# A change to a kernel

A Trainium2 kernel in raw Bass. Each change is traced through the code before it is run; then its result is given, and at the end why.

## The inputs

From the reference program:

~~~python
D_MODEL = 2048
BATCH = 1
SEQ = 1024
DEPTH = 2
CHUNK = 64
Q_BLOCK = 128
N_A_LAYERS = DEPTH // 2
N_B_LAYERS = DEPTH - N_A_LAYERS
MLA_HEADS = 16
MLA_NOPE = 128
MLA_ROPE = 64
MLA_V = 128
Q_RANK = 512
KV_RANK = 512
MLA_WIDTH = MLA_HEADS * MLA_V
MLA_IN = Q_RANK + KV_RANK + MLA_ROPE + MLA_WIDTH
ROPE_THETA = 10000.0
SW_HEADS = 32
SW_KV_HEADS = 4
SW_HEAD_DIM = 64
SW_WIDTH = SW_HEADS * SW_HEAD_DIM
WINDOW = 128
WIN_CHUNKS = WINDOW // CHUNK
ALIBI_MAX_EXP = 8.0
EPS = 1e-6
NEG = -1e30
kernel_name = "yoco_mla_swa_sink_hybrid"
_drawn_inputs = setup_inputs
def setup_inputs(seed: int = 0) -> dict:
    key = jax.random.key(seed)
    ks = jax.random.split(key, 24)
    f32 = jnp.float32
    def w(k, shape, fan_in):
        return jax.random.normal(k, shape, f32) * (fan_in ** -0.5)
    def gain(k, shape):
        return 1.0 + 0.02 * jax.random.normal(k, shape, f32)
    nA, nB = N_A_LAYERS, N_B_LAYERS
    return {
        "x": jax.random.normal(ks[0], (BATCH, SEQ, D_MODEL), f32),
        "a_norm_g": gain(ks[1], (nA, D_MODEL)),
        "a_w_in": w(ks[2], (nA, D_MODEL, MLA_IN), D_MODEL),
        "a_q_norm_g": gain(ks[3], (nA, Q_RANK)),
        "a_w_uq": w(ks[4], (nA, Q_RANK, MLA_HEADS * (MLA_NOPE + MLA_ROPE)), Q_RANK),
        "a_kv_norm_g": gain(ks[5], (nA, KV_RANK)),
        "a_w_ukv": w(ks[6], (nA, KV_RANK, MLA_HEADS * (MLA_NOPE + MLA_V)), KV_RANK),
        "a_qn_g": gain(ks[7], (nA, MLA_NOPE)),
        "a_qr_g": gain(ks[8], (nA, MLA_ROPE)),
        "a_kn_g": gain(ks[9], (nA, MLA_NOPE)),
        "a_kr_g": gain(ks[10], (nA, MLA_ROPE)),
        "a_w_o": w(ks[11], (nA, MLA_WIDTH, D_MODEL), MLA_WIDTH),
        "kv_norm_g": gain(ks[12], (D_MODEL,)),
        "w_kv": w(ks[13], (D_MODEL, 2 * SW_KV_HEADS * SW_HEAD_DIM), D_MODEL),
        "k_norm_g": gain(ks[14], (SW_HEAD_DIM,)),
        "b_norm_g": gain(ks[15], (nB, D_MODEL)),
        "b_w_in": w(ks[16], (nB, D_MODEL, 2 * SW_WIDTH), D_MODEL),
        "b_q_norm_g": gain(ks[17], (nB, SW_HEAD_DIM)),
        "b_sinks": 0.5 * jax.random.normal(ks[18], (nB, SW_HEADS), f32),
        "b_w_o": w(ks[19], (nB, SW_WIDTH, D_MODEL), SW_WIDTH),
    }
def setup_inputs(seed=0):
    import zlib
    import numpy as np
    out = dict(_drawn_inputs(seed))
    spreads = {}
    factors = {'a_norm_g': 8.0,
     'a_q_norm_g': 8.0,
     'a_kv_norm_g': 8.0,
     'a_qn_g': 8.0,
     'a_qr_g': 8.0,
     'a_kn_g': 8.0,
     'a_kr_g': 8.0,
     'kv_norm_g': 8.0,
     'k_norm_g': 8.0,
     'b_norm_g': 8.0,
     'b_q_norm_g': 8.0,
     'b_sinks': 5.718}
    for name, (base, spread) in spreads.items():
        noise = np.random.default_rng([zlib.crc32(name.encode()), seed]).standard_normal(out[name].shape)
        drawn = base * np.exp(spread * noise) if base else spread * noise
        out[name] = __import__('jax').numpy.asarray(drawn.astype(out[name].dtype))
    for name, factor in factors.items():
        out[name] = (out[name] * factor).astype(out[name].dtype)
    return out
~~~

## The kernel

This version passes the check below. Parts that the changes do not touch are left out, as marked.

~~~python
from contextlib import ExitStack
import concourse.bass as bass
from concourse import mybir
F32 = mybir.dt.float32
F32R = mybir.dt.float32r
ALU = mybir.AluOpType
ACT = mybir.ActivationFunctionType
AX = mybir.AxisListType
P = 128
D = 2048
TOK = 1024
NT = TOK // P
BANK = 512
# ... lines 14 to 16 left out
HEADS, NOPE, ROPE, VDIM = 16, 128, 64, 128
QW = NOPE + ROPE
KVW = NOPE + VDIM
GATE_COL = 2 * RANK + ROPE
SCALE_A = float(QW) ** -0.5
SWH, SWKV, SWD, CHUNK = 32, 4, 64, 64
# ... lines 23 to 28 left out
SUB = BANK // P
# ... lines 30 to 34 left out
    first = 0
    for n, run in enumerate(runs):
        count = run["count"]
# ... lines 38 to 40 left out
        after = (runs[n + 1], 0, first + count) if n + 1 < len(runs) else None
# ... lines 42 to 53 left out
    runs = ()
# ... lines 55 to 57 left out
        kt, runs = self.KT, self.runs
# ... lines 59 to 246 left out
        self.summed = sem(f"{name}_summed")
# ... lines 248 to 278 left out
        self.sums = sb("sums", [P, sums])
        self.squared = sem("squared")
        self.summed = sem("summed")
# ... lines 282 to 293 left out
        for _source, squares, _target, sums, _factors in sets:
            nc.vector.tensor_reduce(sums, squares, AX.X, ALU.add).then_inc(self.summed, 1)
        for n, (source, _squares, _target, sums, _factors) in enumerate(sets):
# ... lines 297 to 304 left out
def spread(x, width):
    return x.unsqueeze(len(x.shape)).to_broadcast([*x.shape, width])
# ... lines 307 to 313 left out
        self.products = sem("products")
# ... lines 315 to 319 left out
        nc, half = self.nc, ROPE // 2
# ... lines 321 to 331 left out
        nc, half = self.nc, ROPE // 2
# ... lines 333 to 351 left out
        self.runs = [
            dict(kind="c", width=BANK, count=1, weight=part(0, BANK), gain=gain, swap=True, waits_left=True),
            dict(kind="c", width=BANK, count=1, weight=part(RANK, BANK), gain=gain, swap=True),
            dict(kind="k_r", width=ROPE, count=1, weight=part(2 * RANK, ROPE), gain=gain),
            dict(kind="gate", width=BANK, count=D // BANK, weight=part(GATE_COL, BANK), gain=gain),
        ]
# ... lines 358 to 471 left out
        both = lambda x: x[:, :].rearrange("p (n t) -> p n t", n=2)
# ... lines 473 to 502 left out
        self.runs = [run("q", 0, 1, waits_left=True, **q), run("q", 1, self.PAIRS - 1, **q),
                     run("kv", 0, 1, waits_left=True, **kv), run("kv", 1, self.PAIRS - 1, **kv)]
# ... lines 505 to 524 left out
        half = 2 * NT
# ... lines 526 to 529 left out
        found = []
# ... lines 531 to 547 left out
        kind = run["kind"]
        act.wait_ge(self.out_stored, j * 32 + 16)
        columns = slice(0, QW if kind == "q" else NOPE)
# ... lines 551 to 561 left out
        kind = run["kind"]
# ... lines 563 to 589 left out
        self.runs = [run(0, 1, waits_left=True), run(1, D // BANK - 1)]
# ... lines 591 to 650 left out
        self.runs = [run("kv", io["w_kv"], 0, 1, keep["kv_norm_gain"], waits_left=True),
                     run("q", io["b_w_in"], 0, D // BANK, keep["b_norm_gain"]),
                     run("gate", io["b_w_in"], D, D // BANK, keep["b_norm_gain"])]
# ... lines 654 to 679 left out
        io, kind = self.io, run["kind"]
# ... lines 681 to 685 left out
        half = BANK // 2
# ... lines 687 to 695 left out
class LatentAttention:
    PREPS = 6
    def __init__(self, io, keep):
        self.io, self.keep = io, keep
    def build(self, nc):
        io, keep = self.io, self.keep
        with ExitStack() as ctx:
            sb = lambda n, s, d=F32: ctx.enter_context(nc.sbuf_tensor(f"mla_{n}", s, d))
            ps = lambda n, s: ctx.enter_context(nc.psum_tensor(f"mla_{n}", s, F32))
# ... lines 705 to 718 left out
            neg_max = sb("neg_max", [P, NT])
# ... lines 720 to 726 left out
            og_t = sb("og_t", [P, TOK])
# ... lines 728 to 730 left out
            turn = ps("turn", [P, BANK])
            edge_made = sem("edge_made")
            gain_made = sem("gain_made")
            raw_loaded, gate_loaded = ([sem(f"{n}{b}") for b in range(2)] for n in ("raw_loaded", "gate_loaded"))
# ... lines 735 to 737 left out
            turn_free = sem("turn_free")
# ... lines 739 to 746 left out
            summed = sem("summed")
            inverted = sem("inverted")
            second_taken = sem("second_taken")
            o_taken = sem("o_taken")
            gated = sem("gated")
# ... lines 752 to 776 left out
            def step(h, b, t, lag):
                if t >= lag:
                    return None if known(h, HEADS) else (h, b, t - lag)
                return None if known(h, 0) else (h - 1, 1 - b, NT + t - lag)
# ... lines 781 to 816 left out
            def _(pe):
# ... lines 818 to 822 left out
                def prepare(h, b, u):
                    if u == 0:
                        pe.wait_ge(raw_loaded[b], (h - b) * 24 + 48)
                    tiles = range(u % 2 * SUB, u % 2 * SUB + SUB)
                    raw = kv_raw[b] if u >= 4 else q_raw[b]
                    first = NOPE if u in (2, 3) else 0
                    turn_four(prep_use(h, u), [raw[:, t, first:first + P] for t in tiles])
# ... lines 830 to 848 left out
                def turn_probs(h, t):
                    pe.wait_ge(exped, h * NT + (t + 3))
                    for n in range(2 if wide(t) else 1):
                        pe.wait_ge(p_free[n], h * NT + (t + 1) if n == 0 else h * SUB + (t - SUB + 1))
                        for m in range(n * SUB, min(n * SUB + SUB, t + 1)):
                            last = nc.tensor.transpose(turned[n][:, (m - n * SUB) * P:(m - n * SUB + 1) * P],
                                                       probs[t % 4][:, m * P:(m + 1) * P], ident[:, :])
                        last.then_inc(p_full[n], 1)
# ... lines 857 to 871 left out
                def turn_output(h, b, half):
                    pe.wait_ge(gated, h * NT + (half * SUB + SUB + 2))
                    turn_four(output_use(h, half), [og[b][:, t, :] for t in range(half * SUB, half * SUB + SUB)])
# ... lines 875 to 893 left out
                def body(h, b):
                    for t in range(NT):
                        slot(h, b, t)
                def after(h, b):
                    for t in range(3):
                        slot(h, b, t)
# ... lines 900 to 903 left out
            def _(act):
# ... lines 905 to 907 left out
                def prepare(h, b, u):
                    cols = slice(u % 2 * BANK, u % 2 * BANK + BANK)
                    to, scale = ((qn_hi[b], q_gain_scaled[:, :]), (qr[b], 1.0), (kn_hi[b], k_gain[:, :]))[u // 2]
                    split_hi(prep_use(h, u), prep_hi(h, u), to[:, cols], scale)
                def exp(h, t):
                    act.wait_ge(maxed, h * NT + (t + 1))
                    w = (t + 1) * P
                    nc.scalar.activation(probs[t % 4][:, 0:w], scores[t % 2][:, 0:w], ACT.Exp,
                                         bias=neg_max[:, t:t + 1], accum_out=row_sum[:, t:t + 1]).then_inc(exped, 1)
                def split_probs(h, t):
                    act.wait_ge(summed, h * NT + (t + 1))
                    for n in range(2 if wide(t) else 1):
                        tiles = slice(n * SUB, min(n * SUB + SUB, t + 1))
                        act.wait_ge(p_full[n], h * NT + (t + 1) if n == 0 else h * SUB + (t - SUB + 1))
                        w = (tiles.stop - tiles.start) * P
                        nc.scalar.activation(pt_hi[t % 2][:, tiles, :].rearrange("p a c -> p (a c)"),
                                             turned[n][:, 0:w], ACT.Copy).then_inc(p_hi[n], 1)
                def take_second(h, t):
                    act.wait_ge(summed, h * NT + (t + 3))
                    act.wait_ge(inverted, h * NT + (t + 1))
                    nc.scalar.activation(second[t % 2][:, :], out[:, VDIM:2 * VDIM], ACT.Copy,
                                         scale=inverse[:, t:t + 1]).then_inc(second_taken, 1)
# ... lines 930 to 934 left out
                def slot(h, b, t):
                    if step(h, b, t, 2):
                        at, _, tile = step(h, b, t, 2)
# ... lines 938 to 940 left out
                    if step(h, b, t, 3):
                        at, _, tile = step(h, b, t, 3)
# ... lines 943 to 945 left out
                def body(h, b):
                    for t in range(NT):
                        slot(h, b, t)
                def after(h, b):
                    for t in range(3):
                        slot(h, b, t)
                head_loop(act, body, after)
            @block.vector
            def _(dve):
# ... lines 955 to 961 left out
                def prepare(h, b, u):
                    cols = slice(u % 2 * BANK, u % 2 * BANK + BANK)
                    if u in (2, 3):
                        low = qr[b][ROPE:P, cols]
                        split_lo(prep_hi(h, u), low, low.bitcast(F32), None, rows=slice(ROPE, P))
                    else:
                        hi, lo, scale = (qn_hi[b], qn_lo[b], q_gain_scaled) if u < 2 else (kn_hi[b], kn_lo[b], k_gain)
                        split_lo(prep_hi(h, u), lo[:, cols], hi[:, cols].bitcast(F32), scale[:, :])
                def find_max(h, t):
                    dve.wait_ge(scored, h * NT + (t + 1))
                    nc.vector.tensor_reduce(neg_max[:, t:t + 1], scores[t % 2][:, 0:(t + 1) * P], AX.X, ALU.max,
                                            negate=True).then_inc(maxed, 1)
                def split_probs(h, t):
                    dve.wait_ge(exped, h * NT + (t + 3))
                    nc.vector.reciprocal(inverse[:, t:t + 1], row_sum[:, t:t + 1]).then_inc(inverted, 1)
                    for n in range(2 if wide(t) else 1):
# ... lines 978 to 980 left out
                        flat = lambda x: x[:, tiles, :].rearrange("p a c -> p (a c)")
                        nc.vector.tensor_tensor(flat(pt_lo[t % 2]), turned[n][:, 0:w], flat(pt_hi[t % 2]).bitcast(F32),
                                                ALU.subtract).then_inc(p_free[n], 1)
                def take_output(h, t):
                    dve.wait_ge(second_taken, h * NT + (t + 1))
                    dve.wait_ge(gated, h * NT + (t + 1))
                    nc.vector.scalar_tensor_tensor(out=o[t % 2][:, :], in0=out[:, 0:VDIM], scalar=inverse[:, t:t + 1],
                                                   in1=second[t % 2][:, :], op0=ALU.mult, op1=ALU.add)\
                        .then_inc(o_taken, 1)
                def take_turned(h, half):
                    if half == 0:
                        dve.wait_ge(stored, h * 16 + 16)
                    dve.wait_ge(turn_full, output_use(h, half) + 1)
                    nc.vector.tensor_copy(og_t[:, half * BANK:(half + 1) * BANK], turn[:, :]).then_inc(turn_free, 1)
# ... lines 995 to 1001 left out
                def slot(h, b, t):
                    if not known(h, HEADS):
                        find_max(h, t)
                    if step(h, b, t, 2):
                        at, _, tile = step(h, b, t, 2)
                        split_probs(at, tile)
                    if step(h, b, t, 3):
                        at, _, tile = step(h, b, t, 3)
# ... lines 1010 to 1015 left out
                def body(h, b):
                    for t in range(NT):
                        slot(h, b, t)
                def after(h, b):
                    for t in range(3):
                        slot(h, b, t)
# ... lines 1022 to 1025 left out
            def _(pool):
# ... lines 1027 to 1042 left out
                def apply_gate(h, b, t):
                    if t == 0:
                        pool.wait_ge(gate_loaded[b], (h - b) * 8 + 16)
                    pool.wait_ge(o_taken, h * NT + (t + 2))
                    nc.gpsimd.tensor_tensor(og[b][:, t, :], o[t % 2][:, :], gate[b][:, t, :], ALU.mult)\
                        .then_inc(gated, 1)
                split_v(0, 0)
                def body(h, b):
# ... lines 1051 to 1055 left out
                def after(h, b):
                    for t in range(3):
                        apply_gate(*step(h, b, t, 3))
                head_loop(pool, body, after)
class WindowAttention:
# ... lines 1061 to 1083 stand in the diff
        here = [(k, n) for _t, k, n in self.uses(at) if k in kinds]
        position = 0 if kind is None else here.index((kind, index))
        before = self.PREPS if "prep" in kinds else 0
        if isinstance(h, int):
            return before + position + sum(k in kinds for g in range(h) for _t, k, _n in self.uses(g))
        first = sum(k in kinds for _t, k, _n in self.uses(0))
        return h * len([1 for _t, k, _n in self.uses(1) if k in kinds]) + \
            (before + position + first - len([1 for _t, k, _n in self.uses(1) if k in kinds]))
    def build(self, nc):
        io, keep = self.io, self.keep
        with ExitStack() as ctx:
            sb = lambda n, s, d=F32: ctx.enter_context(nc.sbuf_tensor(f"swa_{n}", s, d))
            ps = lambda n, s: ctx.enter_context(nc.psum_tensor(f"swa_{n}", s, F32))
# ... lines 1097 to 1100 left out
            q_gain = sb("q_gain", [P, 1])
            W, VW = self.KEYS, self.VW
            two = range(2)
# ... lines 1104 to 1122 stand in the diff
            o = [sb(f"o{n}", [P, 4, SWD]) for n in two]
            og = [sb(f"og{b}", [P, NT, 4 * SWD]) for b in two]
            og_t = sb("og_t", [P, 2, TOK])
            scores = [ps(f"scores{n}", [P, 2, BANK]) for n in two]
            turned = ps("turned", [P, BANK])
# ... lines 1128 to 1134 stand in the diff
            sink_loaded = sem("sink_loaded")
            raw_loaded = sem("raw_loaded")
            bias_loaded, gate_loaded = ([sem(f"{n}{b}") for b in two] for n in ("bias_loaded", "gate_loaded"))
            turn_full = sem("turn_full")
            turn_hi = sem("turn_hi")
            turn_free = sem("turn_free")
            v_hi_made = sem("v_hi_made")
# ... lines 1142 to 1147 stand in the diff
            exped = sem("exped")
            p_full = sem("p_full")
            p_hi = sem("p_hi")
            p_free = sem("p_free")
            sink_taken = sem("sink_taken")
            summed = sem("summed")
# ... lines 1154 to 1156 left out
            o_taken = sem("o_taken")
            scaled = sem("scaled")
# ... lines 1159 to 1174 stand in the diff
                return u if known(h, 0) else self.number(h - 1, "prep", u, kinds)
            @block.sync
            def _(sp):
                def load_raw(h, kv):
                    sp.dma_start(q_raw[:, :, :], tokens_first(io["proj_b"])[:, :, bass.ds(h * (4 * SWD) + BANK, 4 * SWD)])\
                      .then_inc(raw_loaded, 16)
                    keys = io["proj_b"][:, bass.ds(kv * SWD, SWD)]
                    values = io["proj_b"][:, bass.ds(kv * SWD + SWKV * SWD, SWD)]
                    for half in two:
# ... lines 1184 to 1191 stand in the diff
                    sp.dma_start(gate[b][:, :, :], tokens_first(io["proj_b"])[:, :, bass.ds(h * (4 * SWD) + (BANK + D), 4 * SWD)])\
                      .then_inc(gate_loaded[b], 16)
                sp.dma_start(sink[:, :, :].rearrange("p a b -> p (a b)"), io["sinks"]).then_inc(sink_loaded, 16)
                load_raw(0, 0)
                load_step_data(0, 0)
                sp.wait_ge(turn_free, self.PREPS + 1)
                sp.wait_ge(v_split, 2)
                load_raw(1, 0)
                def body(h, b, kv_after):
                    if not known(h, 0):
                        sp.wait_ge(gated, h * NT + 2)
                    if not known(h, LAST):
                        load_step_data(h + 1, 1 - b)
                        if not known(h, LAST - 1):
                            sp.wait_ge(turn_free, prep_number(h + 1, self.PREPS - 1) + 2)
                            sp.wait_ge(v_split, h * 2 + 4)
                            load_raw(h + 2, kv_after)
                    if not known(h, 0):
                        sp.wait_ge(turn_free, self.number(h, "out", self.OUTS - 1) + 2)
# ... lines 1211 to 1222 left out
            def _(pe):
                def turn_tiles(use, tiles):
                    pe.wait_ge(turn_free, use + 1)
                    for m, tile in enumerate(tiles):
                        last = nc.tensor.transpose(turn[:, m * P:(m + 1) * P], tile, ident[:, :])
                    last.then_inc(turn_full, 1)
                def prepare(h, u):
                    if u == 0:
                        pe.wait_ge(raw_loaded, h * (16 * RAW) + 16 * RAW)
                    tiles = range(u % 2 * SUB, u % 2 * SUB + SUB)
                    raw, col = (k_raw, 0) if u >= 4 else (q_raw, u // 2 * P)
                    turn_tiles(prep_number(h, u), [raw[:, t, col:col + P] for t in tiles])
                def score(h, b, t):
                    if t == 0:
                        pe.wait_ge(turn_free, self.number(h, None, 0) + 1)
                    pe.wait_ge(biased, h * NT + (t + 1))
                    first = CHUNK if t == 0 else 0
                    keys = slice(t * P - CHUNK + first, t * P + P)
                    rows = slice(t * P, t * P + P)
                    for pair in two:
                        for half in two:
                            part = slice(half * SWD, (half + 1) * SWD)
                            to = scores[t % 2][:, half, pair * W + first:(pair + 1) * W]
                            nc.tensor.matmul(to, q_hi[b][part, pair, rows], k_hi[b][part, keys], start=True, stop=False)
                            nc.tensor.matmul(to, q_hi[b][part, pair, rows], k_lo[b][part, keys], start=False, stop=False)
                            last = nc.tensor.matmul(to, q_lo[b][part, pair, rows], k_hi[b][part, keys],
                                                    start=False, stop=True)
# ... lines 1250 to 1261 stand in the diff
                    if t == 0:
# ... lines 1263 to 1315 stand in the diff
                    cols = slice(u % 2 * BANK, u % 2 * BANK + BANK)
                    to, gain = (k_hi[b][:, cols], k_gain) if u >= 4 else (q_hi[b][:, u // 2, cols], q_gain)
                    act.wait_ge(turn_full, prep_number(h, u) + 1)
                    nc.scalar.activation(to, turn[:, :], ACT.Copy, scale=gain[:, :]).then_inc(turn_hi, 1)
# ... lines 1320 to 1326 stand in the diff
                    act.wait_ge(p_full, h * NT + (t + 1))
# ... lines 1328 to 1336 stand in the diff
                    nc.scalar.activation(second[t % 2][:, :, :].rearrange("p (a b) c -> p a b c", a=2),
                                         out_heads[:, :, :, SWD + 2:VW], ACT.Copy).then_inc(second_taken, 1)
# ... lines 1339 to 1361 stand in the diff
                    cols = slice(u % 2 * BANK, u % 2 * BANK + BANK)
                    hi, lo, gain = (k_hi[b][:, cols], k_lo[b][:, cols], k_gain) if u >= 4 else \
                        (q_hi[b][:, u // 2, cols], q_lo[b][:, u // 2, cols], q_gain)
                    dve.wait_ge(turn_hi, prep_number(h, u, SPLIT) + 1)
# ... lines 1366 to 1375 stand in the diff
                    first = CHUNK if t == 0 else 0
                    dve.wait_ge(scored, h * NT + (t + 1))
                    nc.vector.tensor_tensor(logits[t % 2][:, :, :, first:W], per_head(scores[t % 2], first, W),
                                            bias[b][:, :, :, first:W], ALU.add).then_inc(biased, 1)
                    dve.wait_ge(biased, h * NT + (t + 3))
                    nc.vector.tensor_reduce(four(neg_max[t % 2]), logits[t % 2][:, :, :, first:W + 1], AX.X, ALU.max,
                                            negate=True).then_inc(maxed, 1)
# ... lines 1383 to 1394 stand in the diff
                    nc.vector.tensor_tensor(flat(pt_lo[t % 2]), turned[:, :], flat(pt_hi[t % 2]).bitcast(F32),
                                            ALU.subtract).then_inc(p_free, 1)
                def take_output(h, t):
                    dve.wait_ge(second_taken, h * NT + (t + 1))
                    dve.wait_ge(gated, h * NT + (t + 1))
                    dve.wait_ge(sink_taken, h * NT + (t + 1))
                    nc.vector.tensor_tensor(four(inverse[t % 2]),
                                            out_heads[:, :, :, SWD:SWD + 1].rearrange("p a b c -> p a (b c)"),
                                            four(sink_prob[t % 2]), ALU.add).then_inc(divisor_made, 1)
                    dve.wait_ge(divisor_made, h * NT + (t + 1))
                    nc.vector.reciprocal(inverse[t % 2][:, :], inverse[t % 2][:, :]).then_inc(inverted, 1)
                    nc.vector.tensor_tensor(o[t % 2][:, :, :].rearrange("p (a b) c -> p a b c", a=2),
                                            out_heads[:, :, :, 0:SWD],
                                            second[t % 2][:, :, :].rearrange("p (a b) c -> p a b c", a=2), ALU.add)\
                        .then_inc(o_taken, 1)
                def take_turned(h, x, use):
# ... lines 1411 to 1417 stand in the diff
                dve.wait_ge(gain_made, 1)
# ... lines 1419 to 1449 stand in the diff
                    nc.gpsimd.memset(x[:, :, SWD:SWD + 1].bitcast(F32), 1.0).then_inc(columns_made, 1)
                    nc.gpsimd.memset(x[:, :, SWD + 1:SWD + 2].bitcast(F32), 0.0).then_inc(columns_made, 1)
                nc.gpsimd.memset(ones[:, :], 1.0).then_inc(columns_made, 1)
                pool.wait_ge(columns_made, 9)
                def split_v(h, b):
                    pool.wait_ge(raw_loaded, h * (16 * RAW) + 16 * RAW)
                    if not (isinstance(h, int) and h < 2):
                        pool.wait_ge(summed, (h - 1) * NT + 2)
                    for n, (raw, x) in enumerate(((v_raw, v[b]), (side_raw, v_side[b]))):
                        nc.gpsimd.tensor_tensor(x[:, :, 0:SWD], raw[:, :, :],
                                                ones[0:x.shape[0], :].unsqueeze(1).to_broadcast([x.shape[0], NT, SWD]),
                                                ALU.mult).then_inc(v_hi_made, 1)
                    for n, (raw, x) in enumerate(((v_raw, v[b]), (side_raw, v_side[b]))):
                        pool.wait_ge(v_hi_made, h * 2 + (n + 1))
# ... lines 1464 to 1476 stand in the diff
                        pool.wait_ge(gate_loaded[b], (h - b) * 8 + 16)
                    pool.wait_ge(o_taken, h * NT + (t + 2))
                    x = o[t % 2][:, :, :]
                    nc.gpsimd.tensor_tensor(x, x, spread(inverse[t % 2][:, :], SWD), ALU.mult).then_inc(scaled, 1)
                    pool.wait_ge(scaled, h * NT + (t + 1))
                    to = og[b][:, t, :].rearrange("p (b a c) -> p a b c", a=2, c=SWD)
                    by = gate[b][:, t, :].rearrange("p (b a c) -> p a b c", a=2, c=SWD)
                    nc.gpsimd.tensor_tensor(to, x.rearrange("p (a b) c -> p a b c", a=2), by, ALU.mult)\
                        .then_inc(gated, 1)
                split_v(0, 0)
# ... lines 1487 to 1499 stand in the diff
def encoder(nc, io):
    io = dict(io)
# ... lines 1502 to 1524 left out
def kernel(**inputs):
# ... lines 1526 to 1529 left out
    columns = lambda g: np.ascontiguousarray(g.reshape(-1, P).T)
# ... lines 1531 to 1536 left out
    row, col = np.arange(P)[:, None], np.arange(P + CHUNK)[None, :]
# ... lines 1538 to 1543 left out
    arrays = dict(
# ... lines 1545 to 1550 left out
        sinks=on_all(ordered(a["b_sinks"][0])),
# ... lines 1552 to 1562 left out
~~~

## The check

Each version is built for the chip and then run in the instruction-level simulator with its race detector on. The run must end, and the outputs must be finite and agree with the reference within bounds. A version can fail by a data race, a semaphore race, a deadlock, NaN or inf, wrong values, a read of memory that it has not written, or a refusal by the build. The simulator fills memory that was never written with NaN and refuses most reads of bytes that still belong to an earlier tile.

## Change 1, to the kernel above

~~~diff
--- before.py
+++ after.py
@@ -1061,23 +1061,22 @@
     GROUPS = SWH // 4
     KEYS = P + CHUNK
     PREPS, OUTS = 6, 4
+    OUT_SLOTS = (2, 4, 6, 7)
     VW = 2 * SWD + 2
     def __init__(self, io, keep):
         self.io, self.keep = io, keep
     @classmethod
     def uses(cls, h):
+        if h == cls.GROUPS:
+            return [(0, "side", NT - 2), (1, "side", NT - 1)] + [(3, "out", n) for n in range(cls.OUTS)]
         found = []
         for t in range(NT):
-            if t >= 2:
-                found.append((t, "side", t - 1))
-            elif t == 0 and h != 0:
-                found.append((t, "side", NT - 1))
+            if t >= 3 or (t < 2 and h != 0):
+                found.append((t, "side", (t - 2) % NT))
             if t < cls.PREPS and h != cls.GROUPS - 1:
                 found.append((t, "prep", t))
-            if t >= NT - cls.OUTS and h != 0:
-                found.append((t, "out", t - (NT - cls.OUTS)))
-        if h == cls.GROUPS:
-            found = [(0, "side", NT - 1)] + [(0, "out", n) for n in range(cls.OUTS)]
+            if t in cls.OUT_SLOTS and h != 0:
+                found.append((t, "out", cls.OUT_SLOTS.index(t)))
         return found
     def number(self, h, kind, index, kinds=("side", "prep", "out")):
         at = 1 if not isinstance(h, int) else h
@@ -1104,19 +1103,23 @@
             q_raw = sb("q_raw", [P, NT, 4 * SWD])
             k_raw = sb("k_raw", [P, NT, 2 * SWD])
             v_raw = sb("v_raw", [P, NT, SWD])
-            side_raw = sb("side_raw", [CHUNK, NT, SWD])
+            side_raw = sb("side_raw", [P, NT, SWD])
             gate = [sb(f"gate{b}", [P, NT, 4 * SWD]) for b in two]
             bias = [sb(f"bias{b}", [P, 2, 2, W]) for b in two]
             sink = sb("sink", [P, self.GROUPS, 4])
+            sink_now = sb("sink_now", [P, 4])
             q_hi, q_lo = ([sb(f"{n}{b}", [P, 2, TOK], F32R) for b in two] for n in ("q_hi", "q_lo"))
             k_hi, k_lo = ([sb(f"{n}{b}", [P, TOK], F32R) for b in two] for n in ("k_hi", "k_lo"))
             v = [sb(f"v{b}", [P, NT, VW], F32R) for b in two]
-            v_side = [sb(f"v_side{b}", [CHUNK, NT, VW], F32R) for b in two]
+            v_side = [sb(f"v_side{b}", [P, NT, VW], F32R) for b in two]
             logits = [sb(f"logits{n}", [P, 2, 2, W + 2]) for n in two]
             neg_max = [sb(f"neg_max{n}", [P, 4]) for n in two]
-            probs = [sb(f"probs{n}", [P, 2, 2, W + 2]) for n in two]
+            probs = [sb(f"probs{n}", [P, 4 * CHUNK + 4 * P + 4]) for n in range(4)]
+            parts_of = lambda x: (x[:, 0:4 * CHUNK].rearrange("p (m c) -> p m c", m=4),
+                                  x[:, 4 * CHUNK:4 * W].rearrange("p (m c) -> p m c", m=4),
+                                  x[:, 4 * W:4 * W + 4].unsqueeze(2))
             pt_hi, pt_lo = ([sb(f"{n}{m}", [P, 4, P], F32R) for m in two] for n in ("pt_hi", "pt_lo"))
-            side_hi, side_lo = ([sb(f"{n}{m}", [CHUNK, 4, P], F32R) for m in two] for n in ("side_hi", "side_lo"))
+            side_hi, side_lo = ([sb(f"{n}{m}", [P, 2, P], F32R) for m in two] for n in ("side_hi", "side_lo"))
             sink_prob = [sb(f"sink_prob{n}", [P, 4]) for n in two]
             inverse = [sb(f"inverse{n}", [P, 4]) for n in two]
             second = [sb(f"second{n}", [P, 4, SWD]) for n in two]
@@ -1128,7 +1131,7 @@
             turn = ps("turn", [P, BANK])
             out = ps("out", [P, 2, BANK])
             per_head = lambda x, first, end: x[:, :, 0:2 * W].rearrange("p a (b c) -> p a b c", c=W)[:, :, :, first:end]
-            out_heads = out[:, :, 0:2 * VW].rearrange("p a (b c) -> p a b c", c=VW)
+            out_heads = out[:, :, 0:2 * VW].rearrange("p b (a c) -> p a b c", c=VW)
             four = lambda x: x[:, :].rearrange("p (a b) -> p a b", a=2)
             gain_made = sem("gain_made")
             columns_made = sem("columns_made")
@@ -1142,6 +1145,7 @@
             v_split = sem("v_split")
             scored = sem("scored")
             biased = sem("biased")
+            sink_chosen = sem("sink_chosen")
             sinks_put = sem("sinks_put")
             maxed = sem("maxed")
             lowered = sem("lowered")
@@ -1159,16 +1163,21 @@
             gated = sem("gated")
             stored = sem("stored")
             block = ctx.enter_context(nc.Block())
-            RAW = 6
+            RAW = 8
             LAST = self.GROUPS - 1
             known = lambda h, n: isinstance(h, int) and h == n
+            def step(h, b, t, lag):
+                if t >= lag:
+                    return None if known(h, self.GROUPS) else (h, b, t - lag)
+                return None if known(h, 0) else (h - 1, 1 - b, NT + t - lag)
             SPLIT = ("side", "prep")
-            def group_loop(eng, body):
+            def group_loop(eng, body, after):
                 body(0, 0)
                 with eng.Fori(0, (self.GROUPS - 2) // 2) as i:
                     body(i * 2 + 1, 1)
                     body(i * 2 + 2, 0)
                 body(LAST, LAST % 2)
+                after(self.GROUPS, self.GROUPS % 2)
             def uses_in(h, t):
                 return [(kind, n) for slot, kind, n in self.uses(h if isinstance(h, int) else 1) if slot == t]
             def prep_number(h, u, kinds=("side", "prep", "out")):
@@ -1184,8 +1193,9 @@
                         sp.dma_start(k_raw[:, :, half * SWD:(half + 1) * SWD], tokens_first(keys)).then_inc(raw_loaded, 16)
                     sp.dma_start(v_raw[:, :, :], tokens_first(values)).then_inc(raw_loaded, 16)
                     before = values[CHUNK:TOK - CHUNK, :].rearrange("(t p) w -> p t w", p=P)[0:CHUNK, :, :]
-                    sp.dma_start(side_raw[:, 1:NT, :], before).then_inc(raw_loaded, 16)
-                    sp.dma_start(side_raw[:, 0, :], values[0:CHUNK, :]).then_inc(raw_loaded, 16)
+                    for rows in (slice(0, CHUNK), slice(CHUNK, P)):
+                        sp.dma_start(side_raw[rows, 1:NT, :], before).then_inc(raw_loaded, 16)
+                        sp.dma_start(side_raw[rows, 0, :], values[0:CHUNK, :]).then_inc(raw_loaded, 16)
                 def load_step_data(h, b):
                     sp.dma_start(bias[b][:, :, :, :].rearrange("p a b c -> p (a b c)"),
                                  io["alibi"][:, bass.ds(h * (4 * W), 4 * W)]).then_inc(bias_loaded[b], 16)
@@ -1250,12 +1260,12 @@
                     last.then_inc(scored, 1)
                 def turn_side(h, t, use):
                     pe.wait_ge(exped, h * NT + (t + 1))
-                    turn_tiles(use, [probs[t % 2][:, half, pair, 0:P] for half in two for pair in two])
+                    turn_tiles(use, [probs[t % 4][:, half * P:(half + 1) * P] for half in two])
                 def turn_probs(h, t):
                     pe.wait_ge(exped, h * NT + (t + 1))
                     pe.wait_ge(p_free, h * NT + (t + 1))
-                    for m, (half, pair) in enumerate([(half, pair) for half in two for pair in two]):
-                        last = nc.tensor.transpose(turned[:, m * P:(m + 1) * P], probs[t % 2][:, half, pair, CHUNK:W],
+                    for m in range(4):
+                        last = nc.tensor.transpose(turned[:, m * P:(m + 1) * P], parts_of(probs[t % 4])[1][:, m, :],
                                                    ident[:, :])
                     last.then_inc(p_full, 1)
                 def weigh(h, b, t, side_use):
@@ -1263,53 +1273,55 @@
                         pe.wait_ge(v_split, h * 2 + 2)
                     pe.wait_ge(o_taken, h * NT + (t + 1))
                     pe.wait_ge(p_free, h * NT + (t + 2))
-                    if t >= 1:
+                    if side_use is not None:
                         pe.wait_ge(turn_free, side_use + 2)
                     for m in range(4):
                         half, pair = m // 2, m % 2
-                        both = out[:, half, pair * VW:(pair + 1) * VW]
-                        high = out[:, half, pair * VW:pair * VW + SWD + 2]
+                        both = out[:, pair, half * VW:(half + 1) * VW]
+                        high = out[:, pair, half * VW:half * VW + SWD + 2]
                         products = [(both, pt_hi[t % 2][:, m, :], v[b][:, t, :]),
                                     (high, pt_lo[t % 2][:, m, :], v[b][:, t, 0:SWD + 2])]
                         if t >= 1:
-                            products += [(both, side_hi[t % 2][:, m, :], v_side[b][:, t, :]),
-                                         (high, side_lo[t % 2][:, m, :], v_side[b][:, t, 0:SWD + 2])]
+                            keys = slice(pair * CHUNK, (pair + 1) * CHUNK)
+                            products += [(both, side_hi[t % 2][keys, half, :], v_side[b][keys, t, :]),
+                                         (high, side_lo[t % 2][keys, half, :], v_side[b][keys, t, 0:SWD + 2])]
                         for n, (to, weights, values) in enumerate(products):
                             last = nc.tensor.matmul(to, weights, values, start=n == 0, stop=n == len(products) - 1,
                                                     skip_group_check=True)
                     last.then_inc(summed, 1)
                 def turn_output(h, b, x, use):
-                    first = x % 2 * SUB
+                    first = x // 2 * SUB
                     pe.wait_ge(gated, h * NT + (first + SUB + 2))
-                    turn_tiles(use, [og[b][:, t, x // 2 * P:x // 2 * P + P] for t in range(first, first + SUB)])
+                    turn_tiles(use, [og[b][:, t, x % 2 * P:x % 2 * P + P] for t in range(first, first + SUB)])
                 for u in range(self.PREPS):
                     prepare(0, u)
                 pe.wait_ge(columns_made, 9)
+                def slot(h, b, t):
+                    if not known(h, self.GROUPS):
+                        score(h, b, t)
+                    older, oldest = step(h, b, t, 2), step(h, b, t, 3)
+                    for kind, n in uses_in(h, t):
+                        if kind == "side":
+                            turn_side(older[0], n, self.number(h, kind, n))
+                    if older:
+                        turn_probs(older[0], older[2])
+                    if oldest:
+                        at, parity, tile = oldest
+                        waits = tile >= 1 and t >= 1
+                        weigh(at, parity, tile, self.number(h, "side", tile) if waits else None)
+                    for kind, n in uses_in(h, t):
+                        if kind == "prep":
+                            prepare(h + 1, n)
+                        if kind == "out":
+                            turn_output(h - 1, 1 - b, n, self.number(h, kind, n))
                 def body(h, b):
                     for t in range(NT):
-                        score(h, b, t)
-                        for kind, n in uses_in(h, t):
-                            if kind == "side":
-                                turn_side(h - 1 if t == 0 else h, n, self.number(h, kind, n))
-                        if t >= 1 or not known(h, 0):
-                            turn_probs(h if t >= 1 else h - 1, (t - 1) % NT)
-                        for kind, n in uses_in(h, t):
-                            if kind == "prep":
-                                prepare(h + 1, n)
-                            if kind == "out":
-                                turn_output(h - 1, 1 - b, n, self.number(h, kind, n))
-                        if t >= 2:
-                            weigh(h, b, t - 2, self.number(h, "side", t - 2) if t >= 3 else None)
-                        elif not known(h, 0):
-                            weigh(h - 1, 1 - b, NT - 2 + t, self.number(h, "side", NT - 1))
-                group_loop(pe, body)
-                h, b = LAST, LAST % 2
-                turn_side(h, NT - 1, self.number(h + 1, "side", NT - 1))
-                turn_probs(h, NT - 1)
-                weigh(h, b, NT - 2, self.number(h + 1, "side", NT - 1))
-                weigh(h, b, NT - 1, self.number(h + 1, "side", NT - 1))
-                for x in range(self.OUTS):
-                    turn_output(h, b, x, self.number(h + 1, "out", x))
+                        slot(h, b, t)
+                def after(h, b):
+                    pe.wait_ge(turn_free, self.number(h, None, 0) + 1)
+                    for t in range(4):
+                        slot(h, b, t)
+                group_loop(pe, body, after)
             @block.scalar
             def _(act):
                 def prepare(h, b, u):
@@ -1320,7 +1332,7 @@
                 def split_side(h, t, use):
                     act.wait_ge(summed, h * NT + (t + 1))
                     act.wait_ge(turn_full, use + 1)
-                    nc.scalar.activation(side_hi[t % 2][:, :, :].rearrange("p a c -> p (a c)"), turn[0:CHUNK, :],
+                    nc.scalar.activation(side_hi[t % 2][:, :, :].rearrange("p a c -> p (a c)"), turn[:, 0:2 * P],
                                          ACT.Copy).then_inc(turn_hi, 1)
                 def split_probs(h, t):
                     act.wait_ge(summed, h * NT + (t + 1))
@@ -1328,9 +1340,8 @@
                     nc.scalar.activation(pt_hi[t % 2][:, :, :].rearrange("p a c -> p (a c)"), turned[:, :],
                                          ACT.Copy).then_inc(p_hi, 1)
                 def exp(h, t):
-                    first = CHUNK if t == 0 else 0
-                    act.wait_ge(lowered, h * NT + (t + 1))
-                    x = probs[t % 2][:, :, :, first:W + 1]
+                    act.wait_ge(lowered, h * NT + (t + 3))
+                    x = probs[t % 4][:, 4 * CHUNK if t == 0 else 0:]
                     nc.scalar.activation(x, x, ACT.Exp).then_inc(exped, 1)
                 def take_second(h, t):
                     act.wait_ge(summed, h * NT + (t + 3))
@@ -1339,23 +1350,27 @@
                 act.wait_ge(gain_made, 1)
                 for u in range(self.PREPS):
                     prepare(0, 0, u)
+                def slot(h, b, t):
+                    older, oldest = step(h, b, t, 2), step(h, b, t, 3)
+                    for kind, n in uses_in(h, t):
+                        if kind == "side":
+                            split_side(older[0], n, self.number(h, kind, n))
+                    if older:
+                        split_probs(older[0], older[2])
+                    if oldest:
+                        take_second(oldest[0], oldest[2])
+                    for kind, n in uses_in(h, t):
+                        if kind == "prep":
+                            prepare(h + 1, 1 - b, n)
+                    if not known(h, self.GROUPS):
+                        exp(h, t)
                 def body(h, b):
                     for t in range(NT):
-                        for kind, n in uses_in(h, t):
-                            if kind == "side":
-                                split_side(h - 1 if t == 0 else h, n, self.number(h, kind, n))
-                        if t >= 1 or not known(h, 0):
-                            split_probs(h if t >= 1 else h - 1, (t - 1) % NT)
-                        exp(h, t)
-                        if t < self.PREPS and not known(h, LAST):
-                            prepare(h + 1, 1 - b, t)
-                        if t >= 2 or not known(h, 0):
-                            take_second(h if t >= 2 else h - 1, (t - 2) % NT)
-                group_loop(act, body)
-                split_side(LAST, NT - 1, self.number(LAST + 1, "side", NT - 1))
-                split_probs(LAST, NT - 1)
-                take_second(LAST, NT - 2)
-                take_second(LAST, NT - 1)
+                        slot(h, b, t)
+                def after(h, b):
+                    for t in range(3):
+                        slot(h, b, t)
+                group_loop(act, body, after)
             @block.vector
             def _(dve):
                 def prepare(h, b, u):
@@ -1366,10 +1381,14 @@
                     nc.vector.scalar_tensor_tensor(out=lo, in0=turn[:, :], scalar=gain[:, :], in1=hi.bitcast(F32),
                                                    op0=ALU.mult, op1=ALU.subtract).then_inc(turn_free, 1)
                 def find_max(h, b, t):
+                    if t == 0:
+                        nc.vector.tensor_copy(sink_now[:, :], sink[:, bass.ds(h, 1), :].rearrange("p a b -> p (a b)"))\
+                            .then_inc(sink_chosen, 1)
+                    dve.wait_ge(lowered, h * NT + (t + 1))
                     if t < 2:
+                        dve.wait_ge(sink_chosen, h + 1)
                         nc.vector.tensor_copy(logits[t][:, :, :, W:W + 1].rearrange("p a b c -> p a (b c)"),
-                                              four(sink[:, bass.ds(h, 1), :].rearrange("p a b -> p (a b)")))\
-                          .then_inc(sinks_put, 1)
+                                              four(sink_now)).then_inc(sinks_put, 1)
                         dve.wait_ge(sinks_put, h * 2 + (t + 1))
                     if t == 0:
                         dve.wait_ge(bias_loaded[b], (h - b) * 8 + 16)
@@ -1383,12 +1402,11 @@
                 def split_side(h, t, hi_use):
                     dve.wait_ge(turn_hi, hi_use + 1)
                     flat = lambda x: x[:, :, :].rearrange("p a c -> p (a c)")
-                    nc.vector.tensor_tensor(flat(side_lo[t % 2]), turn[0:CHUNK, :], flat(side_hi[t % 2]).bitcast(F32),
+                    nc.vector.tensor_tensor(flat(side_lo[t % 2]), turn[:, 0:2 * P], flat(side_hi[t % 2]).bitcast(F32),
                                             ALU.subtract).then_inc(turn_free, 1)
                 def split_probs(h, t):
                     dve.wait_ge(exped, h * NT + (t + 1))
-                    nc.vector.tensor_copy(four(sink_prob[t % 2]),
-                                          probs[t % 2][:, :, :, W:W + 1].rearrange("p a b c -> p a (b c)"))\
+                    nc.vector.tensor_copy(sink_prob[t % 2][:, :], probs[t % 4][:, 4 * W:4 * W + 4])\
                       .then_inc(sink_taken, 1)
                     dve.wait_ge(p_hi, h * NT + (t + 1))
                     flat = lambda x: x[:, :, :].rearrange("p a c -> p (a c)")
@@ -1411,7 +1429,7 @@
                     if x == 0:
                         dve.wait_ge(stored, h * 16 + 16)
                     dve.wait_ge(turn_full, use + 1)
-                    nc.vector.tensor_copy(og_t[:, x // 2, x % 2 * BANK:(x % 2 + 1) * BANK], turn[:, :])\
+                    nc.vector.tensor_copy(og_t[:, x % 2, x // 2 * BANK:(x // 2 + 1) * BANK], turn[:, :])\
                         .then_inc(turn_free, 1)
                 nc.vector.tensor_scalar(q_gain[:, :], keep["q_head_gain"][:, :], SCALE_B, None, ALU.mult)\
                     .then_inc(gain_made, 1)
@@ -1419,31 +1437,32 @@
                 dve.wait_ge(sink_loaded, 16)
                 for u in range(self.PREPS):
                     prepare(0, 0, u)
+                def slot(h, b, t):
+                    older, oldest = step(h, b, t, 2), step(h, b, t, 3)
+                    if not known(h, self.GROUPS):
+                        find_max(h, b, t)
+                    for kind, n in uses_in(h, t):
+                        if kind == "side":
+                            split_side(older[0], n, self.number(h, kind, n, SPLIT))
+                    if older:
+                        split_probs(older[0], older[2])
+                    if oldest:
+                        take_output(oldest[0], oldest[2])
+                    for kind, n in uses_in(h, t):
+                        if kind == "prep":
+                            prepare(h + 1, 1 - b, n)
+                        if kind == "out":
+                            take_turned(h - 1, n, self.number(h, kind, n))
                 def body(h, b):
                     for t in range(NT):
-                        find_max(h, b, t)
-                        for kind, n in uses_in(h, t):
-                            if kind == "side":
-                                split_side(h, n, self.number(h, kind, n, SPLIT))
-                        if t >= 1 or not known(h, 0):
-                            split_probs(h if t >= 1 else h - 1, (t - 1) % NT)
-                        for kind, n in uses_in(h, t):
-                            if kind == "prep":
-                                prepare(h + 1, 1 - b, n)
-                            if kind == "out":
-                                take_turned(h - 1, n, self.number(h, kind, n))
-                        if t >= 2 or not known(h, 0):
-                            take_output(h if t >= 2 else h - 1, (t - 2) % NT)
-                group_loop(dve, body)
-                split_side(LAST, NT - 1, self.number(LAST + 1, "side", NT - 1, SPLIT))
-                split_probs(LAST, NT - 1)
-                take_output(LAST, NT - 2)
-                take_output(LAST, NT - 1)
-                for x in range(self.OUTS):
-                    take_turned(LAST, x, self.number(LAST + 1, "out", x))
+                        slot(h, b, t)
+                def after(h, b):
+                    for t in range(4):
+                        slot(h, b, t)
+                group_loop(dve, body, after)
             @block.gpsimd
             def _(pool):
-                for start, count in ((turn_free, 1), (biased, 2), (p_free, 1), (summed, 2), (o_taken, 1), (gated, 2),
+                for start, count in ((turn_free, 1), (biased, 2), (lowered, 2), (p_free, 1), (summed, 2), (o_taken, 1), (gated, 2),
                                      (stored, 16)):
                     pool.sem_inc(start, count)
                 for x in (*v, *v_side):
@@ -1464,13 +1483,12 @@
                         nc.gpsimd.tensor_tensor(x[:, :, SWD + 2:VW], raw[:, :, :], x[:, :, 0:SWD].bitcast(F32),
                                                 ALU.subtract).then_inc(v_split, 1)
                 def lower(h, t):
-                    first = CHUNK if t == 0 else 0
                     pool.wait_ge(maxed, h * NT + (t + 1))
-                    for half in two:
-                        last = nc.gpsimd.tensor_tensor(probs[t % 2][:, half, :, first:W + 1],
-                                                       logits[t % 2][:, half, :, first:W + 1],
-                                                       spread(neg_max[t % 2][:, 2 * half:2 * half + 2], W + 1 - first),
-                                                       ALU.add)
+                    by_head = logits[t % 2][:, :, :, :].rearrange("p a b c -> p (a b) c")
+                    side, own, sinks = parts_of(probs[t % 4])
+                    for to, first, end in (() if t == 0 else ((side, 0, CHUNK),)) + ((own, CHUNK, W), (sinks, W, W + 1)):
+                        last = nc.gpsimd.tensor_tensor(to, by_head[:, :, first:end],
+                                                       spread(neg_max[t % 2][:, :], end - first), ALU.add)
                     last.then_inc(lowered, 1)
                 def apply_gate(h, b, t):
                     if t == 0:
@@ -1487,13 +1505,14 @@
                 def body(h, b):
                     for t in range(NT):
                         lower(h, t)
-                        if t >= 2 or not known(h, 0):
-                            apply_gate(h if t >= 2 else h - 1, b if t >= 2 else 1 - b, (t - 2) % NT)
+                        if step(h, b, t, 3):
+                            apply_gate(*step(h, b, t, 3))
                         if t == 3 and not known(h, LAST):
                             split_v(h + 1, 1 - b)
-                group_loop(pool, body)
-                for t in (NT - 2, NT - 1):
-                    apply_gate(LAST, LAST % 2, t)
+                def after(h, b):
+                    for t in range(3):
+                        apply_gate(*step(h, b, t, 3))
+                group_loop(pool, body, after)
 SCRATCH = dict(c_t=(2 * RANK, TOK), side_a=(TOK, 2 * ROPE + D), q_a=(TOK, HEADS * QW),
                kv_a=(TOK, HEADS * KVW), o_a_t=(D, TOK), x2_t=(D, TOK), proj_b=(TOK, BANK + 2 * D),
                o_b_t=(D, TOK))
~~~

### Trace

1. Hunks in order.
- `uses`: slots of the `turn` bank are reassigned and `OUT_SLOTS` is added; this changes counts on `turn_free`, `turn_full` and `turn_hi`.
- Buffers: `side_raw` and `v_side` go from 64 to 128 partitions, `side_hi/lo` become [P,2,P], `probs` becomes four buffers of 772 columns, and `sink_now` is new.
- `out_heads`: the bank is now chosen by pair.
- Semaphores and helpers: `sink_chosen`, `RAW = 8`, `step`, and `after` in `group_loop`.
- SP: side values are loaded twice, to rows 0:64 and 64:128.
- PE, ACT, DVE: lag 2 for side and probs, lag 3 for weigh and output; drain in `after`.
- DVE: new `lowered` wait and `sink_now` copy; `og_t` indices are swapped.
- Pool: `lowered` starts at 2, `lower` is rewritten, and gating is at lag 3.

2. Use lists, by hand.
- Group 0: sides 1..5 at slots 3..7, preps 0..5 at slots 0..5; 11 uses.
- Middle group: side 6 at slot 0, side 7 at slot 1, sides 1..5 at 3..7, six preps, outs at 2, 4, 6, 7; 17 uses.
- Group 7: the same without preps, 11.
- Group 8: sides 6 and 7, then four outs at slot 3.

Within a slot `uses` appends side, prep, out; PE and DVE run them in that order and ACT runs side, prep. For a register h, `number` gives 17h + 6 + position + 11 - 17; at h=1 that is 17 + position, equal to 6 + 11 + position. For `SPLIT` it is 13h + 6 + position + 11 - 13, also 17 + position at h=1. The counts agree.

3. Does `weigh` always wait for its side operand? At slot 4, tile 1 waits `number(h,"side",1)+2`, and that side ran in slot 3. At slots 1 and 2, tiles 6 and 7 have sides 6 and 7 in this group's list. At slot 0, tile 5 passes `None`, and its side was in the previous group's slot 7. Is it unguarded? `turn_side` for side 6 precedes it on PE and waits `turn_free, use + 1`; with start value 1 that means every earlier use is freed, side 5 included. In group 8 the same holds. Tile 0 has no side. Closed.

4. Layout of `probs`. `lower` puts head m's 64 side columns at 64m, own columns at 256+128m and sinks at 768+m, with m = 2*half+pair from `rearrange("p a b c -> p (a b) c")`. Transposing `probs[t % 4][:, half * P:(half + 1) * P]` puts pair 0 on partitions 0:64 and pair 1 on 64:128. `weigh` reads `side_hi[t % 2][keys, half, :]` with keys by pair, against `v_side[keys, t, :]`, which holds the same values in both halves. The heads match. `sink_prob` copies 768:772 in m order, and `four` splits it as half, pair.

For t=0 the side part is neither lowered nor read: exp starts at column 256 and there is no side 0. At t=4 the same buffer has its side part written before exp reads from 0. No NaN source.

5. PSUM `out`. Pair p writes bank p at columns half*130..+130; 260 of 512 fit. Do different row tiles meet in one bank? Rows 0:64 side products go to bank 0 and rows 64:128 to bank 1; the other products use all 128 rows. The Trainium skill's PSUM page warns about different row tiles in one bank, and the pair-to-bank choice keeps the two half tiles apart. Does `start` for m=2 in bank 0 destroy m=0? It clears bits, not data, and m=0's group is already complete. `out_heads` as "p b (a c) -> p a b c" gives strides 130 for half and 512 for pair, which matches. Both matmul operands start at the same partition, 0 or 64.

6. `probs[t % 4]` reuse. Writer `lower(h,t)` waits `maxed` for t. `find_max(t)` on DVE comes after `split_probs(t-4)` of slot t-2, which waited `p_hi`, behind it `p_full`, behind it the PE transposes; `turn_side(t-4)` precedes these on PE. The sink read was waited through `sink_taken` by `take_output(t-4)` in slot t-1. Ordered, also across groups, since 8 is a multiple of 4.

7. `logits[t % 2]` and `neg_max[t % 2]`. `dve.wait_ge(lowered, h * NT + (t + 1))` with start 2 means t-1 lowers in this group, so tile t-2 is finished. At h=0, t=0 and 1 pass on the start value. exp waits `h * NT + (t + 3)`, which is tile t itself. Only the last of three Pool instructions increments: each core takes its shares in sequence, and completion needs all eight, so the earlier ones are complete as well.

8. `sink_now`: written at t=0 with `sink_chosen`; both readers wait h+1. Its next write comes after the t=1 reader, whose `sinks_put` was waited by DVE itself. Shapes are [P,4] to [P,2,2]. Closed.

9. Raw loads: q 1, k 2, v 1, side 4 make 8, so 128 per group; `raw_loaded` waits use `16 * RAW`. Reloading waits for the last prep and for `v_split` 2h+4, both splits of group h+1, which cover all 128 side rows. The 1.0 and 0.0 column memsets use `x[:, ...]`, so all rows of `v_side` are filled before `columns_made` 9.

10. `v[1-b]` reuse: `split_v(h+1)` on Pool at t=3 waits `summed` 8h+2, all weighs of group h-1. The last of these is in PE slot 2 of group h, so it is reachable and ordered. Group 1's split uses fresh buffers.

11. Operand reuse. ACT `split_side` and `split_probs` for tile t-2 wait `summed` for tile t-4, done by PE in slot t-1. `side_lo` and `pt_lo` follow behind `turn_hi` and `p_hi`. `second`: weigh t' needs `o_taken` for t'-1, so the previous value is used up. `inverse` and `o`: `gated` h*8+t'+1 covers t'-2.

12. Deadlock, middle slot t=4: PE score(4) needs `biased` of tile 2; side 2 needs exp(2), the end of ACT slot 2; weigh(1) needs `o_taken` of tile 0, DVE slot 3, and `p_free` of tile 1, slot 3. ACT take_second(1) needs weigh(1), which precedes PE's prep. DVE find_max(4) needs lower(2). Pool gate(1) needs DVE slot 4, which needs gated tile -1 only. No cycle. Out 0 at slot 2 needs `stored` for group h-2; SP issues that in its body h-1 after slot 7 uses and before waiting for anything of group h.

13. Outputs: x%2 picks the column block and x//2 the token half in both `turn_output` and `og_t`. Outs 0 and 1 need `gated` of tiles 0..3; outs 2 and 3 at slots 6 and 7 need tile 7, gated in Pool slot 2. Drain: `after` gives ACT and Pool tiles 5, 6, 7; PE and DVE add slot 3 for the outs; the final gated wait is 56+10 = 66 = 2+64. The final store lines are left out.

14. Space: `probs` adds 6144 bytes, `side_hi/lo` give back 4096, `sink_now` adds 16; growth is about 2 KiB. The printed buffers come to roughly 161 KiB of 208, leaving ample room for the small unseen ones.

15. Forecast: no fault stands. The riskiest new access is slot 0's `weigh` of tile 5 with no explicit side wait, closed by `pe.wait_ge(turn_free, use + 1)` in the preceding `turn_tiles`. Next is the row-64 product into `out`, closed by the bank-per-pair index. A pass is expected.

Verdict before the run: it passes the check (chance of passing: 86 in 100).

### Result

The version passed the check.

## Why change 1 passed

A near version failed with a data race:

~~~text
PsumBankConflict: PSUM bank conflict (core 0): PE WRITE(swa_out) and the earlier PE WRITE(swa_out) both use PSUM bank 6, partitions 0-31, and nothing orders them: the earlier instruction is PE instruction #12704 and engine PE is only synchronized with PE instructions through #12682. PSUM collision: two Tensor Engine matmuls from different row tiles (stationary operands at SBUF partitions 0 and 64, tiling mode 64x128) write the same PSUM bank quadrant (partitions 0-127 and 0-127) without ordering. The PE array runs different row tiles of one tiling mode concurrently; on trn2 this is NRT error 1004 (PSUM_COLLISION) at 4 or more fp32 columns per matmul and silently wrong sums at 1-2 columns.
[cut]
~~~

From that version to this one:

~~~diff
--- before.py
+++ after.py
@@ -1132,5 +1132,5 @@
             out = ps("out", [P, 2, BANK])
             per_head = lambda x, first, end: x[:, :, 0:2 * W].rearrange("p a (b c) -> p a b c", c=W)[:, :, :, first:end]
-            out_heads = out[:, :, 0:2 * VW].rearrange("p a (b c) -> p a b c", c=VW)
+            out_heads = out[:, :, 0:2 * VW].rearrange("p b (a c) -> p a b c", c=VW)
             four = lambda x: x[:, :].rearrange("p (a b) -> p a b", a=2)
             gain_made = sem("gain_made")
@@ -1278,6 +1278,6 @@
                     for m in range(4):
                         half, pair = m // 2, m % 2
-                        both = out[:, half, pair * VW:(pair + 1) * VW]
-                        high = out[:, half, pair * VW:pair * VW + SWD + 2]
+                        both = out[:, pair, half * VW:(half + 1) * VW]
+                        high = out[:, pair, half * VW:half * VW + SWD + 2]
                         products = [(both, pt_hi[t % 2][:, m, :], v[b][:, t, :]),
                                     (high, pt_lo[t % 2][:, m, :], v[b][:, t, 0:SWD + 2])]
~~~

The side products are the riskiest part. `keys = slice(pair * CHUNK, (pair + 1) * CHUNK)` makes pair 0 a stationary operand at partition 0 and pair 1 one at partition 64, so `weigh` now issues matmuls from two row tiles. The rule is in the Trainium skill's PSUM page and in the message: different row tiles of one tiling mode may not write one bank quadrant without ordering, and program order on PE is not enough.

`both = out[:, pair, half * VW:(half + 1) * VW]`, with `high` likewise, sends every row 0:64 product to the first bank of `out` and every row 64:128 product to the second. `out_heads`, read as "p b (a c) -> p a b c", lets the readers find the same heads.

The near version indexed the bank by `half`, so pairs 0 and 1 of one half shared a bank. Its run reports PE writes to `swa_out`, bank 6, from operands at partitions 0 and 64 in mode 64x128. Bank 6 is the first bank of `out`, so the pair is likely the side products of m=0 and m=1. The full-row products of m=1 issued between them did not order them for the checker.

In the earlier kernel the side operands had 64 partitions, all starting at 0, so `out[:, half, ...]` was safe there.

On a chip. No chip run of this version is shown, and a pass in the simulator leaves that open.

The trace in hindsight. The forecast was right. Step 5 decided it: it asked whether different row tiles meet in one bank and closed on the pair-to-bank index, which is exactly what the near version lacks. Recounted: 11, 17 and 11 uses, the `SPLIT` stride of 13, 128 raw increments per group, growth of 6144 - 4096 + 16 = 2064 bytes, and a final `gated` wait of 66. The printed buffers of step 14 sum to about 161 KiB. Step 15 ranked the unguarded tile 5 `weigh` above the bank choice; the near run shows that the bank choice was the closer risk. The final store in step 13 rests on left-out lines. The pass settles the step 12 ordering for the simulator only.

To carry over. When a change packs 64-row matmul operands into both partition halves, list the start partition and the output bank of each product, and check that products from different row tiles of one tiling mode never share a PSUM bank quadrant unless something beyond PE program order separates them.
